# A change to a kernel

A Trainium2 kernel in Tile. Each change is traced through the code before it is run; then its result is given, and at the end why.

## The inputs

From the reference program:

~~~python
D_MODEL = 1024
BATCH = 1
SEQ = 2048
DEPTH = 1
D_MIX = D_MODEL
HEAD_DIM = 64
ATT_WIDTH = D_MIX // 2
N_Q_HEADS = ATT_WIDTH // HEAD_DIM
N_KV_HEADS = 2
Q_WIDTH = N_Q_HEADS * HEAD_DIM
KV_WIDTH = N_KV_HEADS * HEAD_DIM
HY_WIDTH = D_MIX - ATT_WIDTH
HY_ORDER = 2
IN_PROJ_WIDTH = Q_WIDTH + 2 * KV_WIDTH + (HY_ORDER + 1) * HY_WIDTH
D_FF = 4 * D_MODEL
GRID_W = 64
Q_BLOCK = 128
ROPE_THETA = 10000.0
SHORT_CONV = 3
FILTER_EMB = 33
FILTER_HIDDEN = 64
N_DIRS = 2
N_FILT = HY_ORDER * N_DIRS * HY_WIDTH
SHORT_DECAY_PCT = 0.3
LONG_DECAY_PCT = 1.5
DECAY_TARGET = 1e-2
EPS = 1e-6
kernel_name = 'hymba_attn_hyena_encoder'
~~~

The reference program's inputs, by name, type and shape:

~~~text
x: float32 [1, 2048, 1024]
norm1_g: float32 [1, 1024]
w_in: float32 [1, 1024, 2304]
q_norm_g: float32 [1, 64]
k_norm_g: float32 [1, 64]
hy_conv_w: float32 [1, 3, 1536]
hy_conv_b: float32 [1, 1536]
filt_w1: float32 [1, 33, 64]
filt_b1: float32 [1, 64]
filt_w2: float32 [1, 64, 64]
filt_b2: float32 [1, 64]
filt_w3: float32 [1, 64, 64]
filt_b3: float32 [1, 64]
filt_w4: float32 [1, 64, 2048]
filt_freq: float32 [1, 64]
filt_deltas: float32 [1, 2048]
hy_skip_d: float32 [1, 2, 512]
attn_out_g: float32 [1, 512]
hy_out_g: float32 [1, 512]
w_out: float32 [1, 1024, 1024]
norm2_g: float32 [1, 1024]
w_mlp_in: float32 [1, 1024, 4096]
w_mlp_out: float32 [1, 4096, 1024]
final_g: float32 [1024]
~~~

## The kernel

This version passes the check below. Parts that the changes do not touch are left out, as marked.

~~~python
import math
from contextlib import ExitStack
from itertools import chain, islice
import numpy as np
import concourse.bass as bass
import concourse.tile as tile
from concourse import mybir
from concourse.masks import make_identity
F32 = mybir.dt.float32
F32R = mybir.dt.float32r
I32 = mybir.dt.int32
AF = mybir.ActivationFunctionType
# ... lines 13 to 16 left out
P = 128
SEQ = 2048
DM = 1024
NT = SEQ // P
ND = DM // P
HD = 64
# ... lines 23 to 26 left out
HYW = 512
DFF = 4096
NF = DFF // 256
EPS = 1e-6
RSQRT_BITS = float(0x5F3759DF)
def f32(ap):
    return ap.bitcast(F32)
class Ctx:
    pass
def setup(tc, ctx, a):
# ... lines 37 to 40 left out
    k.dram = ctx.enter_context(tc.tile_pool(name="dram", bufs=1, space=DRAM))
# ... lines 42 to 50 left out
    k.aT_d = k.dram.tile([2, DM, SEQ], F32, name="aT_d")
    k.att_d = k.dram.tile([SEQ, QW], F32, name="att_d")
    k.h_d = k.dram.tile([SEQ, DM], F32, name="h_d")
# ... lines 54 to 59 left out
    k.h2_d = k.dram.tile([SEQ, DM], F32, name="h2_d")
    k.mo_d = k.dram.tile([7, P, 4, 512], F32, name="mo_d")
# ... lines 62 to 66 left out
def sbuf(k, name, bufs=1, **kw):
# ... lines 68 to 70 left out
        self.bufs = {**dict(single), **dict(double)}
# ... lines 72 to 82 left out
def rstd_steps(k, pool, ssq, n, width, name, got):
# ... lines 84 to 87 left out
    nc.vector.tensor_scalar(out=y[:], in0=ssq, scalar1=1.0 / n, scalar2=EPS, op0=ALU.mult, op1=ALU.add)
# ... lines 89 to 94 left out
    nc.vector.scalar_tensor_tensor(out=r[:], in0=e[:], scalar=1.5, in1=r[:], op0=ALU.add, op1=ALU.mult)
    got.append(r)
# ... lines 97 to 100 left out
def spaced(gen, n):
    for i, _ in enumerate(gen):
# ... lines 103 to 105 left out
def mixed(a, na, b, nb):
    while True:
        for gen, n, other in ((a, na, b), (b, nb, a)):
            for _ in range(n):
# ... lines 110 to 116 left out
def pump(gen, n=1):
    for _ in range(n):
# ... lines 119 to 125 left out
XL, FL = 1, 3
def qkv_proj(k, pa, ps, side):
# ... lines 128 to 141 left out
    def load_w(c0, c1):
        for d in range(ND):
            raw = pa.tile([P, c1 - c0], F32, name=f"wraw{c0}", bufs=2)
            nc.sync.dma_start(out=raw[:], in_=w_in[d * P:(d + 1) * P, c0:c1])
            nc.scalar.mul(out=wh[:, d, c0:c1], in_=raw[:], mul=k.g1[:, d:d + 1])
            nc.vector.scalar_tensor_tensor(out=wl[:, d, c0:c1], in0=raw[:], scalar=k.g1[:, d:d + 1],
                                           in1=f32(wh[:, d, c0:c1]), op0=ALU.mult, op1=ALU.subtract)
    def load_x(t):
        xt = pa.tile([P, DM], F32, name="xt", bufs=2)
        nc.sync.dma_start(out=xt[:], in_=x[t * P:(t + 1) * P, :])
        return xt
    def normed(t, xt):
        xs = pa.tile([P, DM], F32, name="xs", bufs=XL + 1)
        ssq = pa.tile([P, 1], F32, name="ssq")
        nc.scalar.activation(out=xs[:], in_=xt[:], func=AF.Square, accum_out=ssq[:])
        r = rstd_from_root(k, pa, ssq[:], DM, 1, "rstd")
        nc.scalar.mul(out=xs[:], in_=xt[:], mul=r[:])
        return xs
    def turned(t, xs):
        hi = pa.tile([P, ND, P], F32R, name="ah", bufs=2)
        lo = pa.tile([P, ND, P], F32R, name="al", bufs=2)
        for d0 in range(0, ND, 4):
# ... lines 164 to 167 left out
            nc.scalar.copy(out=hi[:, d0:d0 + 4], in_=c)
            nc.vector.tensor_sub(out=lo[:, d0:d0 + 4], in0=c, in1=f32(hi[:, d0:d0 + 4]))
        for i, part in enumerate((hi, lo)):
            nc.sync.dma_start(out=k.aT_d[i, :, t * P:(t + 1) * P].rearrange("(d p) t -> p d t", p=P), in_=f32(part[:]))
        return hi, lo
    def project(hi, lo, c0, cw):
        o = ps.get("qk", "qkv")
        for d in range(ND):
            mm3(k, o[:, :cw], hi[:, d], lo[:, d], wh[:, d, c0:c0 + cw], wl[:, d, c0:c0 + cw], d == 0, d == ND - 1)
        return o
    NH = NQ + NKV
    def taken(t, oq, okv):
        y = pa.tile([P, NH, HD], F32, name="y", bufs=2)
        nc.scalar.copy(out=y[:, :NQ], in_=oq[:].rearrange("p (h e) -> p h e", e=HD))
        nc.scalar.copy(out=y[:, NQ:], in_=okv[:, :P].rearrange("p (h e) -> p h e", e=HD))
        v = pa.tile([P, NKV, HD], F32, name="v")
        nc.scalar.copy(out=v[:], in_=okv[:, P:2 * P].rearrange("p (h e) -> p h e", e=HD))
        nc.sync.dma_start(out=k.v_d[t], in_=v[:])
        z = pa.tile([P, NH, HD], F32, name="z", bufs=2)
        nc.scalar.activation(out=z[:, :NQ], in_=oq[:].rearrange("p (h e) -> p h e", e=HD), func=AF.Square)
        nc.scalar.activation(out=z[:, NQ:], in_=okv[:, :P].rearrange("p (h e) -> p h e", e=HD), func=AF.Square)
        cs = pa.tile([P, 2, HD], F32, name="cs", bufs=2)
        nc.sync.dma_start(out=cs[:], in_=a["rope"][t * P:(t + 1) * P])
        for i, s in enumerate((slice(0, NQ), slice(NQ, NH))):
# ... lines 192 to 194 left out
        nc.gpsimd.tensor_mul(out=w[:], in0=y[:], in1=cs[:, 0:1].to_broadcast([P, NH, HD]))
        return y, z, w, cs
    def norm_rope(t, y, z, w, cs):
        ss = pa.tile([P, NH], F32, name="ss")
        nc.vector.tensor_reduce(out=ss[:], in_=z[:], axis=AX.X, op=ALU.add)
# ... lines 200 to 202 left out
        sv = cs[:, 1].rearrange("p (a b e) -> p a b e", a=2, b=2)
# ... lines 204 to 209 left out
        hl = pa.tile([P, NH, 2, HD], F32R, name="hl", bufs=FL)
        nc.scalar.copy(out=hl[:, :, 0], in_=w[:])
        nc.vector.tensor_sub(out=hl[:, :, 1], in0=w[:], in1=f32(hl[:, :, 0]))
        return hl
    def twice(hl):
        kk = pa.tile([P, NKV, 2, 2, HD], F32R, name="kk", bufs=FL - 1)
        nc.gpsimd.tensor_copy(out=kk[:, :, :, 0], in_=f32(hl[:, NQ:]))
        nc.gpsimd.tensor_copy(out=kk[:, :, 0, 1], in_=f32(hl[:, NQ:, 0]))
        nc.gpsimd.tensor_copy(out=kk[:, :, 1, 1], in_=unit[:].unsqueeze(1).to_broadcast([P, NKV, HD]))
        return hl, kk
    def finish(t, hl, kk, g):
        tp = ps.get("tq", "tq", F32R)
        for h in range(4):
            src = hl[:, 4 * g + h] if g < 2 else kk[:, h // 2, h % 2]
            nc.tensor.transpose(tp[:, h * P:(h + 1) * P], src.rearrange("p a e -> p (a e)"), k.identr[:])
        qs = pa.tile([P, 4, P], F32R, name="qs", bufs=3)
        nc.scalar.copy(out=qs[:], in_=f32(tp[:]).rearrange("p (h t) -> p h t", t=P))
        ts = slice(t * P, (t + 1) * P)
        if g < 2:
            dst = k.q_d[4 * g:4 * g + 4, :, ts].rearrange("h p t -> p h t")
        else:
            dst = k.k_d[:, :, :, ts].rearrange("h a p t -> p (h a) t")
        nc.sync.dma_start(out=dst, in_=f32(qs[:]))
    xt, xs, aT, yz, hl = {}, {}, {}, {}, {}
# ... lines 234 to 242 left out
    for i in range(-1 - XL, NT + FL):
# ... lines 244 to 249 left out
        if ending:
            finish(e, *hl[e], 0)
        if 1 < i < NT:
            oq[i] = project(*aT[i], 0, QW)
        if ending:
            finish(e, *hl[e], 1)
        if 0 <= i + 1 < NT:
            aT[i + 1] = turned(i + 1, xs.pop(i + 1))
        if 0 <= i + XL + 1 < NT:
            xs[i + XL + 1] = normed(i + XL + 1, xt.pop(i + XL + 1))
# ... lines 260 to 262 left out
        if ending:
            finish(e, *hl.pop(e), 2)
        if 0 <= i < NT:
            okv = project(*aT.pop(i), QW, 256)
        if 0 <= i - 1 < NT:
            hl[i - 1] = twice(norm_rope(i - 1, *yz.pop(i - 1)))
        if 0 <= i < NT:
            yz[i] = taken(i, oq.pop(i), okv)
    pump(side, 10 ** 6)
def u_proj(k, pu, ps):
# ... lines 273 to 275 left out
    H, NB = 512, 4
# ... lines 277 to 288 left out
    def load_w(b, ct):
# ... lines 290 to 296 left out
        def split():
            for d in range(ND):
                nc.scalar.mul(out=w[:, 0, d], in_=raw[:, d], mul=k.g1[:, d:d + 1])
                if d in UW_VEC:
                    nc.vector.scalar_tensor_tensor(out=w[:, 1, d], in0=raw[:, d], scalar=k.g1[:, d:d + 1],
                                                   in1=f32(w[:, 0, d]), op0=ALU.mult, op1=ALU.subtract)
                else:
                    nc.gpsimd.tensor_mul(out=raw[:, d], in0=raw[:, d], in1=k.g1[:, d:d + 1].to_broadcast([P, P]))
                    nc.gpsimd.tensor_sub(out=w[:, 1, d], in0=raw[:, d], in1=f32(w[:, 0, d]))
                yield
            nc.sync.dma_start(out=k.uw_d[ct], in_=f32(w[:]))
            yield
        return w, split()
    nw, rest = load_w(0, 0)
    aT = [load_a(0, d) for d in range(ND)]
    for _ in rest:
        yield
    for b in range(NB):
        last = b == NB - 1
        for ct in range(nct):
# ... lines 317 to 335 left out
            nc.scalar.copy(out=u[:, lead:lead + H], in_=o[:])
# ... lines 337 to 343 left out
            nc.scalar.activation(out=y[:, :n], in_=u[:, 1:n + 1], func=AF.Identity,
                                 bias=cb[:, ct:ct + 1], scale=cw[:, 1, ct:ct + 1])
            yield
            for tap in (0, 2):
                nc.vector.scalar_tensor_tensor(out=y[:, :n], in0=u[:, tap:tap + n], scalar=cw[:, tap, ct:ct + 1],
                                               in1=y[:, :n], op0=ALU.mult, op1=ALU.add)
            nc.sync.dma_start(out=k.u_d[ct * P:(ct + 1) * P, t0:t0 + n], in_=y[:, :n])
def load_k(k, pool, kv, b, bufs):
    c = []
    for part in range(2):
        t = pool.tile([P, 512], F32R, name="kt", bufs=bufs)
        k.nc.sync.dma_start(out=f32(t[:]), in_=k.k_d[kv, part, :, b * 512:(b + 1) * 512])
        c.append(t)
# ... lines 357 to 365 left out
def load_v(k, pool, half):
    v = pool.tile([P, NT // 2, NKV, HD], F32, name="vt", bufs=1)
    t0 = half * NT // 2
    k.nc.sync.dma_start(out=v[:], in_=k.v_d[t0:t0 + NT // 2].rearrange("t p h e -> p t h e"))
    return v
def attention(k, a1, ps, side):
# ... lines 372 to 393 left out
    def shift(u):
        s = ps.get("sc", "sh")
        nc.tensor.matmul(s[:], ones[:], u.diag[:].rearrange("p h t -> p (h t)"), start=True, stop=True)
        nc.scalar.copy(out=u.q2[HD:], in_=s[HD:].rearrange("p (h t) -> p h t", t=P))
    def weights(u, j):
        s = ps.get("st", "st")
        b, c = j // 4, slice(j % 4 * P, (j % 4 + 1) * P)
        hi, lo = kt[u.kv, b]
        nc.tensor.matmul(s[:], lo[:, c], u.q2[:].rearrange("p h t -> p (h t)"), start=True, stop=False)
        nc.tensor.matmul(s[:], hi[:, c], u.q[:].rearrange("p h t -> p (h t)"), start=False, stop=True)
# ... lines 404 to 410 left out
        else:
            u.os = [a1.tile([P, 512], F32, name="os", bufs=OSB) for i in range(2)]
            for i in range(2):
                rows = slice(i * HD, (i + 1) * HD)
                nc.gpsimd.tensor_add(out=u.os[i][HD:], in0=u.sum[rows], in1=p[rows])
        return u, j, p
    def weighted(u, j, p):
        if j == 0:
            u.o = ps.get("o", "o")
        cols = slice(j % 2 * HD, (j % 2 + 1) * HD)
        nc.tensor.matmul(u.o[cols], vt[j // 8][:, j % 8, u.kv], p[:], start=j < 2, stop=j > 13)
        if j == 15:
            for i in range(2):
                nc.scalar.copy(out=u.os[i][:HD], in_=u.o[i * HD:(i + 1) * HD])
# ... lines 425 to 437 left out
    def begin(n):
        u = Ctx()
        u.kv, u.t = n // NT, n % NT
        u.q, u.q2 = qs.pop(n)
        if n + 1 < NKV * NT:
            qs[n + 1] = load_q(k, n + 1)
        if n == 0:
            vt.append(load_v(k, a1, 1))
# ... lines 446 to 456 left out
    for step in range(-AHEAD, total + FIN + 1):
        if 0 <= step < total:
            hold.append(weights(units[step // 16], step % 16))
# ... lines 460 to 462 left out
        if i < total:
            if i % 16 == 0:
                units.append(begin(i // 16))
# ... lines 466 to 493 left out
NOP = 8
NRAW = 4
def mix_weights(k, pool, part):
    nc, a = k.nc, k.a
    wo, raws = [], []
    for c in range(4):
        r0 = (4 * part + c) * P
        raw = pool.tile([P, DM], F32, name="oraw", tag="raw", bufs=NRAW)
        (nc.scalar if part else nc.sync).dma_start(out=raw[:], in_=a["w_out"][0, r0:r0 + P, :])
        raws.append(raw)
    yield
    for c, raw in enumerate(raws):
        g = k.go[:, 4 * part + c:4 * part + c + 1]
        hi, lo = (k.wa.tile([P, DM], F32R, name="wo", tag="op", bufs=NOP) for _ in range(2))
        nc.scalar.mul(out=hi[:], in_=raw[:], mul=g)
        nc.vector.scalar_tensor_tensor(out=lo[:], in0=raw[:], scalar=g, in1=f32(hi[:]),
                                       op0=ALU.mult, op1=ALU.subtract)
        wo.append((hi, lo))
# ... lines 512 to 524 left out
def operand_parts(k, src):
    hi = k.wa.tile([P, 4, P], F32R, name="oh", bufs=2)
    lo = k.wa.tile([P, 4, P], F32R, name="ol", bufs=2)
    k.nc.scalar.copy(out=hi[:], in_=src)
    k.nc.vector.tensor_sub(out=lo[:], in0=src, in1=f32(hi[:]))
    return hi, lo
def att_operands(k, ps, t, got):
# ... lines 532 to 537 left out
    ssq = k.wa.tile([P, 16], F32, name="assq", bufs=2)[:, :1]
    nc.scalar.activation(out=sq[:].rearrange("p c t -> p (c t)"), in_=ax[:], func=AF.Square, accum_out=ssq)
# ... lines 540 to 543 left out
    got.extend(operand_parts(k, tp[:].rearrange("p (c t) -> p c t", t=P)))
    yield from rstd_steps(k, k.wa, ssq, QW, 1, "ar", got)
def hy_load(k, n, t):
    first = n < 2
    parts = []
    for i in range(2):
        name = "mx" if n % 3 == 2 else ("oh", "ol")[i]
        p = k.wa.tile([P, 4, P], F32R, name=name, bufs=2)
        src = k.zp_d[i, :, t * P:(t + 1) * P].rearrange("(c p) t -> p c t", p=P)
        for c in range(4 if first else 1):
            cs = slice(c, c + 1) if first else slice(0, 4)
            k.nc.sync.dma_start(out=f32(p[:, cs]), in_=src[:, cs])
        parts.append(p)
    return parts
def project(k, ps, j, h, wo, hi, lo, r):
    d = ps.get("s", "op")
    js = slice(j * 512, (j + 1) * 512)
    for c in range(4):
        mm3(k, d[:], hi[:, c], lo[:, c], wo[c][0][:, js], wo[c][1][:, js], c == 0, c == 3)
        yield
    k.nc.vector.scalar_tensor_tensor(out=h, in0=d[:], scalar=r[:], in1=h, op0=ALU.mult, op1=ALU.add)
def att_part(k, pool, ps, ts):
    nc, x = k.nc, k.a["x"][0]
    ops = []
    yield from att_operands(k, ps, ts[0], ops)
    for i, t in enumerate(ts):
        nxt = []
        steps = att_operands(k, ps, ts[i + 1], nxt) if i + 1 < len(ts) else iter(())
        for j in range(2):
            at = slice(t * P, (t + 1) * P), slice(j * 512, (j + 1) * 512)
            h = pool.tile([P, 512], F32, name="h", bufs=HB)
            nc.sync.dma_start(out=h[:], in_=x[at])
            for _ in project(k, ps, j, h[:], k.wo0, *ops):
                pump(steps)
                yield
            nc.sync.dma_start(out=k.h_d[at], in_=h[:])
        ops = nxt
CYCLE = (5, 1), (1, 0), (2, 0), (3, 1), (6, 0), (4, 1), (7, 0)
USES = 1, 2, 6, 7, 5, 3, 4
def products(n):
    return [(i - back, p) for i in range(n + 1) for p, back in CYCLE if 0 <= i - back < n]
def left_sums(engine, s1, s2, s3, s4, a11, a12, a21, a22):
    engine.tensor_add(out=s1, in0=a21, in1=a22)
    engine.tensor_sub(out=s2, in0=s1, in1=a11)
    engine.tensor_sub(out=s3, in0=a11, in1=a21)
    engine.tensor_sub(out=s4, in0=a12, in1=s2)
def right_sums(engine, t1, t2, t3, b11, b12, b22):
    engine.tensor_sub(out=t1, in0=b12, in1=b11)
    engine.tensor_sub(out=t2, in0=b22, in1=t1)
    engine.tensor_sub(out=t3, in0=b22, in1=b12)
M_SLOT = {1: 0, 2: 1, 3: 3, 4: 6, 5: 4, 6: 5, 7: 2}
def mix(k, mo, pool, ps, wo, mlp):
    nc, a = k.nc, k.a
    g2 = pool.tile([P, ND], F32, name="g2", bufs=1)
    nc.scalar.dma_start(out=g2[:], in_=a["norm2_g"][0].rearrange("(d p) -> p d", p=P), allow_slow_non_contiguous=True)
    k.mh, k.ml = ([mo.tile([P, 4, 512], F32R, name=f"m{part}{i}", bufs=1) for i in range(7)] for part in "hl")
    order = [(half, i, s) for half in range(2) for i in range(4) for s in range(2)]
    tiles = [8 * half + 4 * s + i for half, i, s in order]
    hr, = k.hr
# ... lines 603 to 611 stand in the diff
        if u.d is None:
            u.d = [ps.get("s", "op") for _ in range(2)]
        js = slice(j * 512, (j + 1) * 512)
        for c in cs:
            mm3(k, u.d[j][:], u.parts[0][:, c], u.parts[1][:, c], wo[c][0][:, js], wo[c][1][:, js], c == 0, c == 3)
    def added(u, j):
# ... lines 618 to 643 stand in the diff
            for d in range(4):
                nc.tensor.transpose(u.tp[:, c, d * P:(d + 1) * P], u.m[:, (4 * c + d) * P:(4 * c + d + 1) * P],
# ... lines 646 to 651 stand in the diff
            k.sb = pool.tile([P, 5, 4, P], F32, name="sb", bufs=1)
        b = k.sb if s else k.sa
        for c in range(2):
# ... lines 655 to 682 stand in the diff
        u = queue.pop(0)
        if n + 2 < NT:
            queue.append(load(n + 2))
        if n == NT - 2:
            next(mlp)
        if n == 0:
            v = queue[0]
            for w in (u, v):
                for j in range(2):
                    products(w, j, (0, 1, 2))
            for j in range(2):
                products(u, j, (3,))
        elif n == 1:
            for j in range(2):
                products(u, j, (3,))
        elif n < NT - 1:
            for j in range(2):
                products(u, j, range(4))
        else:
            for c in range(4):
                for j in range(2):
# ... lines 704 to 711 stand in the diff
            turned(old)
# ... lines 713 to 732 stand in the diff
    NB = 2 * DFF // 256
    raws, sums, ops, blk = {}, {}, {}, {}
    k.mi = None
    def load(n):
        raws[n] = []
        for i in range(2):
            raw = mo.tile([P, ND, P], F32, name="w1raw", tag="raw", bufs=NRAW)
            f0 = n % (NB // 2) * 256 + i * P
            nc.sync.dma_start(out=raw[:], in_=a["w_mlp_in"][0, :, f0:f0 + P].rearrange("(d p) f -> p d f", p=P))
            raws[n].append(raw)
    def prepare(n, p):
        if p == 6 and n == 0:
            load(1)
        if p == 1:
            q = {f"{r + 1}{c + 1}": raws[n][r][:, 4 * c:4 * c + 4] for r in range(2) for c in range(2)}
            sums[n] = {1: q["11"], 2: q["12"], 4: q["22"], 0: q}
        if p == 6:
            t = [k.mi.tile([P, 4, P], F32, name=f"ws{i}", bufs=1 + (i == 3))[:] for i in range(4)]
            q = sums[n][0]
            left_sums(nc.gpsimd if n else nc.vector, *t, q["11"], q["12"], q["21"], q["22"])
            sums[n].update({3: t[3], 5: t[0], 6: t[1], 7: t[2]})
        op = k.wa.tile([P, 2, 4, P], F32R, name="wop", tag="op", bufs=NOP)
        nc.scalar.copy(out=op[:, 0], in_=sums[n][p])
        nc.vector.tensor_sub(out=op[:, 1], in0=sums[n][p], in1=f32(op[:, 0]))
        ops[n, p] = op
        if p == 4 and n + 2 < NB:
            load(n + 2)
    def right(p):
        j = M_SLOT[p]
        nc.sync.dma_start(out=f32(k.ml[j][:]), in_=k.mo_d[j])
        nc.scalar.copy(out=k.mh[j][:], in_=f32(k.ml[j][:]))
        nc.vector.tensor_sub(out=k.ml[j][:], in0=f32(k.ml[j][:]), in1=f32(k.mh[j][:]))
    def tile(name, bufs):
        return k.mi.tile([P, 512], F32, name=name, bufs=bufs)
    def extra(name, tag, bufs):
        return k.wa.tile([P, 512], F32, name=name, tag=tag, bufs=bufs)
    def add(x, u, name="r", bufs=4, t=None):
        t = t or tile(name, bufs)
        nc.vector.tensor_add(out=t[:], in0=x, in1=u[:])
        return t
    def keep(n, p, t):
        half, f = n // (NB // 2), n % (NB // 2)
        nc.sync.dma_start(out=k.H_d[p - 1, f, half], in_=t[:])
    def square(t, vector):
        if vector:
            nc.vector.scalar_tensor_tensor(out=t[:], in0=t[:], scalar=0.0, in1=t[:], op0=ALU.max, op1=ALU.mult)
        else:
            nc.scalar.activation(out=t[:], in_=t[:], func=AF.Relu)
            nc.gpsimd.tensor_mul(out=t[:], in0=t[:], in1=t[:])
    def bank(p):
        return ps.get("x", "g")[:, 0] if p in (7, 3) else ps.get("s", "g")[:]
    def product(n, p):
        op, j, g = ops.pop((n, p)), M_SLOT[p], bank(p)
        for c in range(4):
            mm3(k, g, op[:, 0, c], op[:, 1, c], k.mh[j][:, c], k.ml[j][:, c], c == 0, c == 3)
        return g
    load(0)
    yield
    seq = products(NB)
    early = []
    for x in seq[:2]:
        prepare(*x)
        early.append(product(*x))
# ... lines 796 to 798 left out
    for i, (n, p) in enumerate(seq):
# ... lines 800 to 806 left out
        if p == 1:
            b.p1 = tile("sn", 2)
            nc.scalar.copy(out=b.p1[:], in_=g)
        elif p == 2:
            b.a11 = add(g, b.p1, t=extra("a11", "mx", 2))
            square(b.a11, True)
            keep(n, 1, b.a11)
        elif p == 6:
            b.u2 = add(g, b.p1, "u2", 1)
        elif p == 7:
            b.g7 = g
            b.v = add(g, b.u2)
        elif p == 5:
            b.u4 = add(g, b.u2, "u4", 1)
            b.a22 = add(b.g7, b.u4)
            square(b.a22, True)
            keep(n, 4, b.a22)
        elif p == 3:
            b.a21 = add(g, b.u4)
# ... lines 826 to 828 left out
            keep(n, 5, b.s1)
            nc.gpsimd.tensor_sub(out=b.s2[:], in0=b.s1[:], in1=b.a11[:])
            keep(n, 6, b.s2)
            nc.gpsimd.tensor_sub(out=b.a21[:], in0=b.a11[:], in1=b.a21[:])
            keep(n, 7, b.a21)
        elif p == 4:
            nc.vector.tensor_add(out=b.v[:], in0=g, in1=b.v[:])
            square(b.v, False)
            keep(n, 2, b.v)
            s4 = extra("s4", "sq", 1)
            nc.gpsimd.tensor_sub(out=s4[:], in0=b.v[:], in1=b.s2[:])
            keep(n, 3, s4)
OUT_ORDER = 1, 6, 7, 4, 2, 5, 3
def mlp_out(k, pool, ps):
# ... lines 843 to 846 left out
    for t in range(8):
        hs[0, t] = pool.tile([P, DM], F32, name="hs0", bufs=8)
    k.gf = pool.tile([P, DM], F32, name="gf", bufs=1)
    held = {"o": [pool.tile([P, DM], F32, name="o", bufs=4)], "wr": [], "ah": [], "x": [], "bh": [], "ar": []}
    def get(name, shape, bufs, dtype=F32):
        if held[name]:
            return held[name].pop()
# ... lines 854 to 858 left out
    def parts_h():
        return get("ah", [P, 2, DM], 3, F32R)
    def parts_w():
        return get("bh", [P, 2, 512], 3, F32R)
    def raw_h():
        return get("ar", [P, DM], 3)
    for name, new in ("wr", raw_w), ("ah", parts_h):
        held[name] = [new()]
    for t in range(8):
        hs[1, t] = pool.tile([P, DM], F32, name="hs1", bufs=8)
# ... lines 869 to 894 left out
    def split_w(out, src):
        nc.scalar.copy(out=out[0], in_=src)
        nc.vector.tensor_sub(out=out[1], in0=src, in1=f32(out[0]))
    def prepare(i):
        p, f = steps[i]
        raw = hraw.pop(i)
        hops[i] = h = parts_h()
        if i:
            nc.scalar.copy(out=h[:, 0], in_=raw[:])
# ... lines 904 to 908 left out
        elif p == 6:
            nc.gpsimd.tensor_sub(out=x2[f][:], in0=x2[f][:], in1=wraw.pop(i)[:])
# ... lines 911 to 915 left out
        else:
            b11, src = wraw.pop(i)
            nc.gpsimd.tensor_sub(out=src[:], in0=src[:], in1=b11[:])
# ... lines 919 to 921 left out
        if not i:
            for g in range(2):
                s = slice(g * 512, (g + 1) * 512)
                nc.scalar.copy(out=h[:, 0, s], in_=raw[:, s])
# ... lines 926 to 930 left out
    def load_hs(s, t):
        r0 = t // 4 * DM + s * 512 + t % 4 * P
        nc.sync.dma_start(out=hs[s, t][:], in_=k.h2_d[r0:r0 + P, :])
    def done(p, t, y):
        def add(engine, s, c, x):
            h = hs[s, t][:, c * 512:(c + 1) * 512]
            engine.tensor_add(out=h, in0=x[:], in1=h)
        if p == 1:
            if t % 2 == 0:
                pair = get("o", [P, DM], 4)
                u[t], u[t + 1] = pair[:, :512], pair[:, 512:]
            nc.scalar.copy(out=u[t][:], in_=y[:])
            add(nc.gpsimd, 0, 0, u[t])
        elif p in (6, 7):
            nc.vector.tensor_add(out=u[t][:], in0=y[:], in1=u[t][:])
            add(nc.gpsimd, p - 6, 1, u[t])
            if p == 7:
                add(nc.gpsimd, 1, 0, u[t])
        else:
            for s, c in {4: [(1, 0)], 2: [(0, 0)], 5: [(1, 1), (0, 1)], 3: [(0, 1)]}[p]:
                add(nc.vector, s, c, y)
    def final(s, t):
        h = hs[s, t]
        o = get("o", [P, DM], 4)
        ssq = pool.tile([P, 1], F32, name="fs", bufs=2)
        nc.scalar.activation(out=o[:], in_=h[:], func=AF.Square, accum_out=ssq[:])
        r = rstd_from_root(k, pool, ssq[:], DM, 1, "rf")
        nc.vector.scalar_tensor_tensor(out=o[:], in0=h[:], scalar=r[:], in1=k.gf[:], op0=ALU.mult, op1=ALU.mult)
        r0 = t // 4 * DM + s * 512 + t % 4 * P
# ... lines 960 to 964 left out
    nc.sync.dma_start(out=k.gf[:], in_=a["final_g"].unsqueeze(0).to_broadcast([P, DM]))
    for i, (p, f) in enumerate(steps):
# ... lines 967 to 974 left out
        h = hops.pop(i)
# ... lines 976 to 993 left out
def sin_argument(k, pool, ps, bias, freq):
# ... lines 995 to 997 left out
    nc.vector.tensor_scalar(out=x[:], in0=ps, scalar1=bias, scalar2=freq, op0=ALU.add, op1=ALU.mult)
    nc.vector.tensor_scalar(out=n[:], in0=x[:], scalar1=1.0 / (2.0 * math.pi), scalar2=MAGIC,
                            op0=ALU.mult, op1=ALU.add)
    nc.vector.tensor_scalar(out=n[:], in0=n[:], scalar1=MAGIC, scalar2=None, op0=ALU.subtract)
    for c in TWO_PI:
        nc.vector.scalar_tensor_tensor(out=x[:], in0=n[:], scalar=-c, in1=x[:], op0=ALU.mult, op1=ALU.add)
# ... lines 1004 to 1006 left out
def filter_hidden(k, f1, ps):
# ... lines 1008 to 1016 left out
    for i in range(2):
        h = slice(i * H, (i + 1) * H)
# ... lines 1019 to 1035 left out
    for b in range(4):
        z = f1.tile([66, 512], F32, name="z", bufs=2)
        nc.sync.dma_start(out=z[:], in_=a["zT"][:, b * 512:(b + 1) * 512])
        args.append(argument(w1[:], z[:], fb[:, 0:1]))
# ... lines 1040 to 1042 left out
    for b in range(4):
        args.append(argument(w2[:], hid[b][:], fb[:, 1:2]))
        yield
    hid = sines(args)
    for b0 in range(0, 4, 2):
        args = []
        for b in (b0, b0 + 1):
            for i in range(2):
                args.append(argument(w3[:, i], hid[b][:], fb[:, 2:3]))
                yield
        for n, h3 in enumerate(sines(args)):
            b, i = b0 + n // 2, n % 2
            s = slice(b * 512, (b + 1) * 512)
            nc.scalar.copy(out=k.hc[:, i, s], in_=h3[:])
            nc.vector.tensor_sub(out=k.hc[H:, i, s], in0=h3[H:], in1=f32(k.hc[H:, i, s]))
def filter_taps(k, f1, ps):
# ... lines 1059 to 1061 left out
    for c in range(4):
# ... lines 1063 to 1065 left out
        nc.scalar.copy(out=w4h[:, c], in_=w4[:])
# ... lines 1067 to 1078 left out
    for b in range(4):
        s = slice(b * 512, (b + 1) * 512)
        for i in range(2):
            tr = f1.tile([P, 512], F32, name="tr", bufs=2)
            nc.sync.dma_start(out=tr[:], in_=a["trow"][i:i + 1, s].to_broadcast([P, 512]))
            for o in range(2):
                for ct in range(4):
                    ci = o * 8 + i * 4 + ct
                    cs = slice(ct * P, (ct + 1) * P)
                    ex = f1.tile([P, 512], F32, name="ex", bufs=2)
                    nc.scalar.activation(out=ex[:], in_=tr[:], func=AF.Exp, scale=dn[:, ci:ci + 1])
                    d = ps.get("u", "ft")
                    for part, w in enumerate((w4h, w4l)):
                        nc.tensor.matmul(d[:], w[:, o * 2 + i, cs], k.hc[:, i, s], start=part == 0, stop=part == 1)
# ... lines 1093 to 1098 left out
                    nc.sync.dma_start(out=k.taps_d[o, cs, i * SEQ + b * 512:i * SEQ + (b + 1) * 512], in_=tp[:])
                    nc.scalar.activation(out=ex[:], in_=tp[:], func=AF.Abs,
                                         accum_out=ab[:, o, ct, 4 * i + b:4 * i + b + 1])
                    yield
    total = f1.tile([P, 2, 4], F32, name="total")
    nc.vector.tensor_reduce(out=total[:], in_=ab[:], axis=AX.X, op=ALU.add)
# ... lines 1105 to 1117 left out
class Tables:
    def __init__(self, k, pool, half):
        self.k, self.pool, self.half = k, pool, half
        self.keys = [*EDGES, *range(1, 16)]
        self.ready = {}
        for _ in EDGES:
            self.ahead()
    def ahead(self):
        if not self.keys:
            return
        nc, half, k1 = self.k.nc, self.half, self.keys.pop(0)
        if k1 in EDGES:
            t = self.pool.tile([P, 2, P], F32, name=f"te{half}", bufs=2)
            nc.sync.dma_start(out=t[:], in_=self.k.a["dft_edges"][half, k1 // 16])
        else:
            t = self.pool.tile([P, 1, P], F32, name=f"tw{half}", bufs=TB)
            nc.sync.dma_start(out=t[:, 0], in_=self.k.a["dft_turns"][half, k1 - 1])
# ... lines 1135 to 1137 left out
class Feed:
    def __init__(self, k, name, table, src, engines, bufs, wait=0):
# ... lines 1140 to 1145 left out
        self.src = [(blocks(v), gb) for v in src for gb in range(v.shape[0] * v.shape[1] // (4 * P * P))]
# ... lines 1147 to 1150 left out
    def fill(self, fold=True):
        more = True
        while more:
            more = False
            if self.loaded < self.limit and self.loaded - self.folded < self.xb:
                view, gb = self.src[self.loaded]
                x = self.mem.tile([P, 4, P], F32, name="x", bufs=self.xb)
                self.k.nc.sync.dma_start(out=x[:], in_=view[:, 4 * gb:4 * gb + 4])
                self.x.append(x)
                self.loaded += 1
                more = True
            if fold and self.x and self.folded - self.used < self.eb - 1:
                self.e.append(self.fold(self.x.pop(0)))
                self.folded += 1
                more = True
    def fold(self, x):
        engine = self.engines[self.folded % len(self.engines)](self.k.nc)
        e = self.mem.tile([P, 4, P], F32, name="e", bufs=self.eb)
        back = x[:][:, :, ::-1][:, :, :HF]
        engine.tensor_add(out=e[:, :, :HF], in0=x[:, :, :HF], in1=back)
        engine.tensor_sub(out=e[:, :, HF:], in0=x[:, :, :HF], in1=back)
        return e
    def get(self):
        self.fill()
        self.used += 1
        return self.e.pop(0)
    def close(self):
        self.pool.__exit__(None, None, None)
def unload(k, A, s, n):
    nc = k.nc
    to = A[:, 4 * n:4 * n + 4]
    dst = to.rearrange("p g (k r c) -> p (g k) r c", r=2, c=4)
    src = s[:].rearrange("p (k r c) -> p k r c", r=2, c=4)
    copy, scale = ((nc.scalar.copy, nc.scalar.mul), (nc.vector.tensor_copy, nc.vector.tensor_scalar_mul))[n % 2]
    copy(to[:HF].rearrange("p g m -> p (g m)"), s[:HF])
    copy(dst[HF:, :, 0], src[HF:, :, 1])
    scale(dst[HF:, :, 1], src[HF:, :, 0], -1.0)
def by_freq(ap):
    return ap.rearrange("p g (f c) -> p f g c", c=4)
def fwd_dft(k, ps, tables, Af, j):
    res = []
    for i, k1 in enumerate(EDGES if j == 0 else (j,)):
        t = tables.ready.pop(k1)
# ... lines 1194 to 1197 left out
        res.append((k1, d))
# ... lines 1199 to 1202 left out
    k.feed = Feed(k, "tx", k.a["dft_taps"], [k.taps_d[0], k.taps_d[1]], FOLD, FEED_F)
def filter_dft(k, g1, ps, side):
    nc, a = k.nc, k.a
    A = g1.tile([P, P, P], F32, name="A")[:]
    Af = by_freq(A)
    rot = g1.tile([P, 17, 3], F32, name="rot")
    nc.scalar.dma_start(out=rot[:], in_=a["dft_shift"])
    for o in range(2):
        tables = Tables(k, g1, 0)
        for gb in range(32):
            s = ps.get("s", "fs")
            e = k.feed.get()
            for g in range(4):
                nc.tensor.matmul(s[:, g * P:(g + 1) * P], e[:, g], k.feed.table[:], start=True, stop=True)
            unload(k, A, s, gb)
            if o == 0 and 8 <= gb < 16 and gb % 2:
                k.wo0 = next(k.weights)
            if o == 0 and gb >= 24:
                pump(side)
        if o == 0:
            k.feed.fill()
        else:
            k.feed.close()
            k.feed = Feed(k, "ux", a["dft_data"], [k.u_d[0:HYW], k.z_d], (gps,), FEED_C, 16)
        pump(side, PUMP_F[0])
        for j in range(16):
            tables.ahead()
            for k1, d in fwd_dft(k, ps, tables, Af, j):
                f = g1.tile([P, 2, HYW], F32, name="F", bufs=3)
                nc.scalar.mul(out=f[:], in_=d[:], mul=rot[:, k1, 0:1])
                for ri in range(2):
                    nc.vector.scalar_tensor_tensor(out=f[:, ri], in0=d[:, 1 - ri], scalar=rot[:, k1, 1 + ri:2 + ri],
                                                   in1=f[:, ri], op0=ALU.mult, op1=ALU.add)
                nc.sync.dma_start(out=k.F_d[o, k1], in_=f[:])
            pump(side, PUMP_F[1])
def vec(nc):
    return nc.vector
def gps(nc):
    return nc.gpsimd
FOLD = gps, vec, gps, gps
PUMP_F = 6, 2
FB = 6
FOLD_C = 8
PUMP_C = 4, 1, 3, 1
def hy_sums(k, cz):
    nc = k.nc
    n2 = cz.tile([P, HYW // 8], F32, name="n2")
    src = k.n2_d.rearrange("(g c) -> c g", c=8)
    for c in range(8):
        nc.scalar.dma_start(out=n2[c * NT:(c + 1) * NT], in_=src[c:c + 1].to_broadcast([NT, HYW // 8]),
                            allow_slow_non_contiguous=True)
    mask = cz.tile([P, NT], F32, name="mask")
    nc.vector.tensor_reduce(out=mask[:], in_=k.ident[:].rearrange("p (c j) -> p j c", j=NT), axis=AX.X, op=ALU.add)
    sel = cz.tile([P, HYW // 8, NT], F32, name="sel")
    nc.vector.tensor_mul(out=sel[:], in0=mask[:].unsqueeze(1).to_broadcast([P, HYW // 8, NT]),
                         in1=n2[:].unsqueeze(2).to_broadcast([P, HYW // 8, NT]))
    nc.vector.memset(k.hssq[:], 0.0)
    return sel
def conv(k, o, c1, ps, side):
# ... lines 1262 to 1267 stand in the diff
        if gb == 8:
            fwd, inv = (Tables(k, c1, half) for half in range(2))
        e = k.feed.get()
        for b in range(2):
            s = ps.get("s", "cs")
            for g in range(2):
                nc.tensor.matmul(s[:, g * 256:(g + 1) * 256], e[:, 2 * b + g], k.feed.table[:], start=True, stop=True)
            unload(k, A, s, 2 * gb + b)
    k.feed.fill()
    def product(k1, d):
        F = c1.tile([P, 2, HYW], F32, name="F", bufs=FB)
        y = F[:]
        nc.sync.dma_start(out=y, in_=k.F_d[o, k1])
        t2 = c1.tile([P, 2, HYW], F32, name="t2", bufs=2)
        nc.vector.tensor_mul(out=t2[:], in0=d[:], in1=y[:, ::-1])
        return F, t2, d
    def product_sums(F, t2, d):
        y = F[:]
        nc.vector.tensor_mul(out=y, in0=d[:], in1=y)
        nc.gpsimd.tensor_sub(out=y[:, 0], in0=y[:, 0], in1=y[:, 1])
        nc.gpsimd.tensor_add(out=y[:, 1], in0=t2[:, 0], in1=t2[:, 1])
        return F
    def put(f, s):
        nc.scalar.copy(out=Af[:, f], in_=s[:].rearrange("p (g c) -> p g c", c=4))
    def inverse(j, ys):
        for i, k1 in enumerate(EDGES if j == 0 else (j,)):
            t, y = inv.ready.pop(k1), ys[i]
            if j == 0:
                s = ps.get("s", "b")
                for ri in range(2):
                    nc.tensor.matmul(s[:], t[:, ri], y[:, ri], start=ri == 0, stop=ri == 1)
                put(i, s)
                continue
            for ri in range(2):
                s = ps.get("s", "b")
                nc.tensor.matmul(s[:], t[:, 0], y[:, ri], start=True, stop=True)
                put(2 * j + ri, s)
    hold = []
    pump(side, PUMP_C[0])
    for j in range(16):
        fwd.ahead()
        if j > 1:
            inv.ahead()
        got = [product(*x) for x in fwd_dft(k, ps, fwd, Af, j)]
        hold.append((j, [product_sums(*x) for x in got]))
        if len(hold) > 2:
            inverse(*hold.pop(0))
        pump(side, PUMP_C[1])
    while hold:
        inv.ahead()
        inverse(*hold.pop(0))
        pump(side, PUMP_C[2])
    def turned(gb):
        b = c1.tile([P, 2, 512], F32, name="b", bufs=2)
        for half in range(2):
            tp = ps.get("s", "bt")
            for g in range(4):
                nc.tensor.transpose(tp[:, g * P:(g + 1) * P], A[:, (4 * gb + g) * 2 + half], k.ident[:])
            nc.scalar.copy(out=b[:, half], in_=tp[:])
        return b[:].rearrange("p h (g q m) -> p h q g m", q=2, m=HF)
    d4 = c1.tile([P, 2, 2, P], F32, name="d4")
    nc.sync.dma_start(out=d4[:], in_=a["idft"])
    if o:
# ... lines 1331 to 1340 stand in the diff
        nc.vector.tensor_add(out=k.hssq[:], in0=to[:, :NT], in1=k.hssq[:])
    nxt = turned(0)
    for gb in range(16):
        cur = nxt
        if gb < 15:
            nxt = turned(gb + 1)
        if o and gb < 11:
            pump(side, 10 ** 6 if gb == 10 else PUMP_C[3])
        both = c1.tile([P, 2, HYW], F32, name="both", tag="F", bufs=FB)
        gx, y = (both[:, i].rearrange("p (g m) -> p g m", m=P) for i in range(2))
        nc.sync.dma_start(out=gx, in_=gate[:, 4 * gb:4 * gb + 4])
        pair = ps.get("x", "yo")
        yo = pair[:, 0].rearrange("p (q g m) -> p q g m", q=2, m=HF)
# ... lines 1354 to 1360 stand in the diff
        nc.vector.tensor_add(out=y[:, :, :HF], in0=yo[:, 0], in1=odd)
        nc.vector.tensor_sub(out=y[:, :, ::-1][:, :, :HF], in0=yo[:, 0], in1=odd)
        nc.gpsimd.tensor_mul(out=gx, in0=y, in1=gx)
        if o == 0:
            nc.sync.dma_start(out=dst[0][:, 4 * gb:4 * gb + 4], in_=gx)
# ... lines 1366 to 1382 stand in the diff
    k.hr = []
    pump(rstd_steps(k, k.wa, k.hssq[:], QW, NT, "hr", k.hr), 3)
    cz_pool.__exit__(None, None, None)
def filter_positions():
    p = np.arange(SEQ)
    q = (SEQ - p) % SEQ
    return p, q
def filter_features():
    f = np.float32
    t = np.linspace(0.0, 1.0, SEQ, dtype=f)
    bands = 16
    w = (f(2.0 * math.pi) * np.arange(SEQ, dtype=f) / f(SEQ)).astype(f)
    ang = (w[:, None] * np.linspace(1e-4, bands - 1, bands, dtype=f)[None, :]).astype(f)
    z = np.concatenate([t[:, None], np.cos(ang), -np.sin(ang)], axis=-1).astype(f)
    p, q = filter_positions()
    return (np.ascontiguousarray(np.concatenate([z[p].T, z[q].T], axis=0)),
            np.ascontiguousarray(np.stack([t[p], t[q]])))
def packed(n1, k1ri):
    k1, im = (k1ri // 2, k1ri % 2) if k1ri > 1 else (16 * k1ri, 0)
    return 2.0 * np.pi * ((n1 * k1) % 32) / 32.0, im, k1
def dft_tables():
    f32 = np.float32
    fwd = np.zeros((32, 32))
    inv = np.zeros((32, 32))
    n1 = np.arange(32)
    for c in range(32):
        ang, im, k1 = packed(n1, c)
        fwd[:, c] = -np.sin(ang) if im else np.cos(ang)
        inv[c, :] = (-np.sin(ang) if im else np.cos(ang)) * ((1.0 if k1 in (0, 16) else 2.0) / 4096.0)
    taps = np.zeros((4, 32, 32, 4))
    for c in range(4):
        taps[c, :, :, c] = fwd
    data = np.zeros((8, 16, 2, 32, 4))
    for c in range(8):
        data[c, :, c // 4, :, c % 4] = fwd[:16]
    idft = np.zeros((32, 4, 2, 2, 8, 16))
    for half in range(2):
        for c in range(4):
            idft[:, c, 0, half, half * 4 + c] = inv[:, :16]
            idft[:2, c, 1, half, half * 4 + c] = -inv[:2, :16]
            idft[2::2, c, 1, half, half * 4 + c] = inv[3::2, :16]
            idft[3::2, c, 1, half, half * 4 + c] = -inv[2::2, :16]
    k1, k2 = np.arange(17)[:, None], np.arange(P)[None, :]
    ang = 2.0 * np.pi * (k1 + 32 * k2) / 4096.0
    at = (np.arange(HF) - 63.5)[:, None]
    turns = np.zeros((2, 15, P, P))
    edges = np.zeros((2, 2, P, 2, P))
    for f in range(17):
        cs, sn = np.cos(at * ang[f]), np.sin(at * ang[f])
        if f in EDGES:
            i = f // 16
            edges[0, i, :HF, 0], edges[0, i, HF:, 1] = cs, (-sn if i else sn)
            edges[1, i, :, 0, :HF], edges[1, i, :, 1, HF:] = cs.T, sn.T
        else:
            turns[0, f - 1] = np.concatenate([cs, sn])
            turns[1, f - 1] = turns[0, f - 1].T
    shift = np.stack([np.cos(63.5 * ang), np.sin(63.5 * ang), -np.sin(63.5 * ang)], -1).transpose(1, 0, 2)
    return {"dft_taps": taps.reshape(P, P).astype(f32), "dft_data": data.reshape(P, 2 * P).astype(f32),
            "idft": idft.reshape(P, 2, 2, P).astype(f32), "dft_turns": turns.astype(f32),
            "dft_edges": edges.astype(f32), "dft_shift": np.ascontiguousarray(shift.astype(f32))}
def rope_table():
    row = np.repeat(np.arange(SEQ // 64, dtype=np.float32), 64)
    col = np.tile(np.arange(64, dtype=np.float32), SEQ // 64)
    half = HD // 2
    inv = np.float32(10000.0) ** (-np.arange(0, half, 2, dtype=np.float32) / np.float32(half))
# ... lines 1448 to 1495 left out
def kernel(**inputs):
# ... lines 1497 to 1505 left out
    a["out"] = nc.dram_tensor("out", (1, SEQ, DM), F32, kind="ExternalOutput").ap()
# ... lines 1507 to 1510 left out
~~~

## The check

Each version is built for the chip and then run in the instruction-level simulator with its race detector on. The run must end, and the outputs must be finite and agree with the reference within bounds. A version can fail by a data race, a semaphore race, a deadlock, NaN or inf, wrong values, a read of memory that it has not written, or a refusal by the build. The simulator fills memory that was never written with NaN and refuses most reads of bytes that still belong to an earlier tile. Tile gives a tile its slot at its first write; tiles of one tag take their slots in the order in which the code first writes them, while other ready work may be reordered; a deadlock over slots is found when the kernel is built.

## Change 1, to the kernel above

~~~diff
--- before.py
+++ after.py
@@ -603,9 +603,9 @@
     def load(n):
         u = Ctx()
         u.n, u.t, u.order = n, tiles[n], order[n]
-        u.parts = hy_load(k, n, u.t)
         u.h = pool.tile([P, DM], F32, name="h", bufs=3)
         nc.sync.dma_start(out=u.h[:], in_=k.h_d[u.t * P:(u.t + 1) * P, :])
+        u.parts = hy_load(k, n, u.t)
         u.d = None
         return u
     def products(u, j, cs):
@@ -618,26 +618,22 @@
         js = slice(j * 512, (j + 1) * 512)
         nc.vector.scalar_tensor_tensor(out=u.h[:, js], in0=u.d[j][:], scalar=hr[:, u.t:u.t + 1], in1=u.h[:, js],
                                        op0=ALU.mult, op1=ALU.add)
-    def squared(u, j):
-        js = slice(j * 512, (j + 1) * 512)
-        nc.scalar.activation(out=u.m[:, js], in_=u.h[:, js], func=AF.Square, scale=DM ** -0.5,
-                             accum_out=u.ssq[:, j:j + 1])
+    def squared(u):
+        nc.scalar.activation(out=u.m[:], in_=u.h[:], func=AF.Square, scale=DM ** -0.5, accum_out=u.ssq[:])
     def room(u):
         u.m = mo.tile([P, DM], F32, name="m", tag="raw", bufs=NRAW)
-        u.ssq = pool.tile([P, 2], F32, name="r2s", bufs=2)
+        u.ssq = pool.tile([P, 1], F32, name="r2s", bufs=2)
     def normed(u):
         nc.sync.dma_start(out=k.h2_d[u.t * P:(u.t + 1) * P, :], in_=u.h[:])
         y, r, e = (pool.tile([P, 1], F32, name=f"r2{x}", bufs=2) for x in "yre")
-        nc.vector.tensor_scalar(out=y[:], in0=u.ssq[:, 0:1], scalar1=u.ssq[:, 1:2], scalar2=EPS,
-                                op0=ALU.add, op1=ALU.add)
+        nc.vector.tensor_scalar(out=y[:], in0=u.ssq[:], scalar1=EPS, scalar2=None, op0=ALU.add)
         nc.scalar.activation(out=e[:], in_=y[:], func=AF.Sqrt)
         nc.vector.reciprocal(out=r[:], in_=e[:])
         nc.vector.tensor_mul(out=e[:], in0=r[:], in1=r[:])
         nc.vector.scalar_tensor_tensor(out=e[:], in0=e[:], scalar=-0.5, in1=y[:], op0=ALU.mult, op1=ALU.mult)
         nc.vector.scalar_tensor_tensor(out=r[:], in0=e[:], scalar=1.5, in1=r[:], op0=ALU.add, op1=ALU.mult)
-        for j in range(2):
-            js = slice(j * 512, (j + 1) * 512)
-            nc.vector.tensor_scalar_mul(out=u.m[:, js], in0=u.h[:, js], scalar1=r[:])
+        nc.vector.tensor_scalar_mul(out=u.m[:, :512], in0=u.h[:, :512], scalar1=r[:])
+        nc.scalar.mul(out=u.m[:, 512:], in_=u.h[:, 512:], mul=r[:])
     def turned(u):
         u.tp = ps.get("x", "mt")
         for c in range(2):
@@ -646,6 +642,7 @@
                                     k.ident[:])
     def taken(u):
         half, i, s = u.order
+        cs = slice(i * P, (i + 1) * P)
         if s == 0:
             k.sa = pool.tile([P, 2, 4, P], F32, name="sa", bufs=2)
         else:
@@ -655,28 +652,33 @@
             for d in range(4):
                 nc.scalar.mul(out=b[:, c, d], in_=u.tp[:, c, d * P:(d + 1) * P], mul=g2[:, 4 * c + d:4 * c + d + 1])
         if s:
-            sums(half, i, k.sa, k.sb)
-    def sums(half, i, sa, sb):
-        cs = slice(i * P, (i + 1) * P)
-        ops = [sa[:, 0], sa[:, 1], sb[:, 0], sb[:, 1], sb[:, 2], sb[:, 3], sb[:, 4]]
-        engine = nc.gpsimd if half and i == 3 else nc.vector
-        def keep(j):
-            if half:
-                nc.sync.dma_start(out=k.mo_d[j, :, :, cs], in_=ops[j])
-                return
-            nc.scalar.copy(out=k.mh[j][:, :, cs], in_=ops[j])
-            (nc.gpsimd if j in MIX_POOL else nc.vector).tensor_sub(out=k.ml[j][:, :, cs], in0=ops[j],
-                                                                   in1=f32(k.mh[j][:, :, cs]))
-        jobs.append(lambda: engine.tensor_sub(out=sb[:, 2], in0=sb[:, 0], in1=sa[:, 0]))
-        jobs.append(lambda: engine.tensor_sub(out=sb[:, 3], in0=sb[:, 1], in1=sb[:, 2]))
-        jobs.append(lambda: engine.tensor_sub(out=sb[:, 0], in0=sb[:, 1], in1=sb[:, 0]))
-        jobs.append(lambda: engine.tensor_sub(out=sb[:, 4], in0=sa[:, 1], in1=sb[:, 3]))
-        for j in (4, 0, 5, 1, 6, 2, 3):
-            jobs.append(lambda j=j: keep(j))
-    def work(n):
-        for _ in range(min(n, len(jobs))):
-            jobs.pop(0)()
-    jobs = []
+            op = [k.sa[:, 0], k.sa[:, 1]] + [k.sb[:, j] for j in range(5)]
+            b11, b21, b12, b22, t1, t2, t4 = op
+            engine = nc.gpsimd if half and i == 3 else nc.vector
+            def keep(*js):
+                for j in js:
+                    dst = k.mo_d[j, :, :, cs] if half else f32(k.ml[j][:, :, cs])
+                    nc.sync.dma_start(out=dst, in_=op[j])
+            def sub(out, in0, in1, *js):
+                engine.tensor_sub(out=out, in0=in0, in1=in1)
+                keep(*js)
+            keep(0, 1)
+            sums.append(lambda: sub(t1, b12, b11, 4))
+            sums.append(lambda: sub(t2, b22, t1, 5, 3))
+            sums.append(lambda: sub(b12, b22, b12, 2))
+            sums.append(lambda: sub(t4, b21, t2, 6))
+            if not half:
+                splits.extend((j, cs) for j in (0, 1, 5, 3, 4, 2, 6))
+    def add_up(n):
+        for _ in range(min(n, len(sums))):
+            sums.pop(0)()
+    def split(n):
+        for _ in range(min(n, len(splits))):
+            j, cs = splits.pop(0)
+            hi, lo = k.mh[j][:, :, cs], k.ml[j][:, :, cs]
+            nc.scalar.copy(out=hi, in_=f32(lo))
+            nc.vector.tensor_sub(out=lo, in0=f32(lo), in1=f32(hi))
+    sums, splits = [], []
     queue = [load(0), load(1)]
     old = older = None
     for n in range(NT):
@@ -704,8 +706,8 @@
                     products(u, j, (c,))
         if old:
             added(old, 1)
-            squared(old, 1)
-            work(1)
+            squared(old)
+            add_up(2)
             normed(old)
             if older:
                 taken(older)
@@ -713,20 +715,19 @@
         room(u)
         if n < NT - 1:
             added(u, 0)
-            squared(u, 0)
-            work(5)
+            split(3)
         older, old = old, u
+    split(99)
     next(mlp)
     for j in range(2):
         added(old, j)
-        squared(old, j)
+    squared(old)
+    add_up(99)
     normed(old)
     taken(older)
-    work(99)
     turned(old)
     taken(old)
-    work(99)
-MIX_POOL = 4, 5, 6
+    add_up(99)
 LEAD = 5
 def mlp_in(k, mo, ps):
     nc, a = k.nc, k.a
@@ -1262,6 +1263,8 @@
     nc, a = k.nc, k.a
     gate = blocks(k.u_d[(o + 1) * HYW:(o + 2) * HYW])
     dst = [blocks(k.zp_d[i]) for i in range(2)] if o else [blocks(k.z_d)]
+    if o:
+        sel = hy_sums(k, c1)
     A = c1.tile([P, P, P], F32, name="A")[:]
     Af = by_freq(A)
     for gb in range(16):
@@ -1331,10 +1334,15 @@
         k.feed.close()
         cz_pool = sbuf(k, "cz", side="right")
         cz = cz_pool.__enter__()
-        sel = hy_sums(k, cz)
         weights = mix_weights(k, cz, 1)
         next(weights)
-    squares = []
+    squares, made = [], None
+    def parts(gb, z, z2, hl):
+        nc.scalar.activation(out=z2, in_=z, func=AF.Square)
+        squares.append((gb, z2))
+        nc.vector.tensor_sub(out=hl[:, 1], in0=z, in1=f32(hl[:, 0]))
+        for i in range(2):
+            nc.sync.dma_start(out=dst[i][:, 4 * gb:4 * gb + 4], in_=f32(hl[:, i]))
     def ssq_add(to, gb, z2):
         for g in range(4):
             nc.tensor.matmul(to[:, :NT], z2[:, g], sel[:, 4 * gb + g], start=g == 0, stop=g == 3)
@@ -1354,7 +1362,7 @@
         for q in range(2):
             for half in range(2):
                 nc.tensor.matmul(yo[:, q], d4[:, q, half], cur[:, half, q], start=half == 0, stop=half == 1)
-        if len(squares) > 1:
+        if squares:
             ssq_add(pair[:, 1], *squares.pop(0))
         odd = c1.tile([P, 2, HYW], F32, name="odd", tag="t2", bufs=2)[:, 0, :4 * HF].rearrange("p (g m) -> p g m", m=HF)
         nc.scalar.copy(out=odd, in_=yo[:, 1])
@@ -1366,17 +1374,16 @@
             k.feed.limit += 1
             k.feed.fill(gb >= FOLD_C)
             continue
-        nc.scalar.activation(out=y, in_=gx, func=AF.Square)
-        squares.append((gb, y))
-        hl = cz.tile([P, 2, 4, P], F32R, name="zp", bufs=2)
+        hl = cz.tile([P, 2, 4, P], F32R, name="zp", bufs=3)
         nc.gpsimd.tensor_copy(out=hl[:, 0], in_=gx)
-        nc.vector.tensor_sub(out=hl[:, 1], in0=gx, in1=f32(hl[:, 0]))
-        for i in range(2):
-            nc.sync.dma_start(out=dst[i][:, 4 * gb:4 * gb + 4], in_=f32(hl[:, i]))
+        if made:
+            parts(*made)
+        made = gb, gx, y, hl
         if gb > 10:
             k.wo1 = next(weights, None) or k.wo1
     if not o:
         return
+    parts(*made)
     pair = ps.get("x", "yo")
     for i, x in enumerate(squares):
         ssq_add(pair[:, i], *x)
~~~

### Trace

1. The diff in order.
 - `load`: the `h` tile and its DMA now come before `hy_load`.
 - `squared`: one [P,1024] Square with `accum_out=u.ssq`, where `u.ssq` shrinks from [P,2] to [P,1].
 - `normed`: `y` is ssq + EPS. The second half of `u.m` is scaled on ScalarE.
 - `taken`: it now issues DMAs of `op[j]` into `f32(k.ml[j])` (half 0) or `k.mo_d` (half 1). It queues four lambdas in `sums` and seven `(j, cs)` pairs in `splits`.
 - `add_up` and `split` replace `work`. `split` reads `k.ml[j]`, writes `k.mh[j]`, then rewrites `k.ml[j]`.
 - Main loop: `add_up(2)` sits before `normed(old)`, `split(3)` at the loop end and `split(99)` before `next(mlp)`.
 - `conv`: `hy_sums` moves to pool `c1` at the start of o=1. `zp` goes to 3 buffers. The square, the subtraction and the stores are deferred one trip through `made`, and the pop condition becomes `if squares`.

2. `load`. The `h` and part tiles have different tags, so the first-write order inside each tag is unchanged: `h` per n, and `oh`/`ol`/`mx` per n. This closes.

3. `squared` and `normed`. The old sum was two halves of `Square(DM**-0.5 * h)` added together, and the new one is the whole row. `u.m` [P,1024] is first written by the Square in the following trip, after `room(u)`. At the n=NT-1 trip `room(u)` runs, then `added(old,0)` and `added(old,1)` follow, then `squared(old)`. In a middle trip, `added(u,0)` ran in the trip before and `added(old,1)` just before the Square. Both halves of `h` are therefore complete. `tensor_scalar` with one scalar and `scalar2=None` has the same form as in `sin_argument`. `nc.scalar.mul` with a [P,1] `r` matches `normed` in `qkv_proj`. Both operands are in SBUF. Nothing is wrong here.

4. Index map in `taken`. `op` = [sa0, sa1, sb0, sb1, sb2, sb3, sb4], so b11=0, b21=1, b12=2, b22=3, t1=4, t2=5, t4=6. The four subtractions match the old jobs:
 - t1 = b12-b11
 - t2 = b22-t1
 - b12 = b22-b12
 - t4 = b21-t2

 The `keep` calls are (0,1) at once, then 4, then (5,3), then 2, then 6. All seven slots get a DMA. The arithmetic is complete, so the remaining matter is when each DMA is written relative to its split.

5. Does every `split(j)` come after `keep(j)` in the code? The splits order is 0, 1, 5, 3, 4, 2, 6. Trips by hand:
 - n=0: no `old`; `split(3)` on an empty list.
 - n=1: old=u0, no `older`; splits empty.
 - n=2: older=u0, `taken(u0)`, order (0,0,0), s=0, so it only fills `k.sa`.
 - n=3: `add_up(2)` runs first with `sums` empty. Then `taken(u1)`, order (0,0,1), s=1: `keep(0,1)` issues the DMAs to `k.ml[0]` and `k.ml[1]`, `sums` gets four lambdas and `splits` gets seven pairs. `turned(u2)` and `room(u3)` follow, and n < 15, so `added(u3,0)` and `split(3)` run.

 `split(3)` pops (0), (1) and (5). For j=5 it executes `nc.scalar.copy(out=hi, in_=f32(lo))` with lo = `k.ml[5][:, :, 0:128]`.

6. Who has written `k.ml[5]` by then? The tile `ml5` comes from `mo.tile(..., bufs=1)` with no memset in any printed line. Its only half-0 writer is `keep(5,3)` inside the second lambda, first run by `add_up(2)` at n=4. Even `t2` itself is uncomputed at n=3. `right` loads `k.ml` too, but it belongs to the MLP generator, whose first `next` comes at n=14. The read at n=3 is therefore the first access to the tile. Tile orders accesses as the code gives them, so no wait can place a later DMA before this copy.

7. A correction possibility: `splits` might hold earlier entries that push j=5 to a later trip. At n=3 this is the first s=1 unit, so the list was empty, and `split(3)` takes exactly the first three.

8. Next trip, n=4: `add_up(2)` runs t1 with keep(4), then t2 with keep(5,3). `split(3)` pops 3, 4 and 2, but keep(2) is in the third lambda, run at n=5. So j=2 is also read unwritten. At n=5, `add_up(2)` runs keep(2) and keep(6). `taken(u3)` adds the next seven, and `split(3)` pops 6, 0 and 1; slot 6 is written in time. The later DMAs to slots 5 and 2 would also overwrite the split low parts with raw sums, so values would be wrong besides.

9. `conv`, `made` and `squares`. At gb=1 `parts(0)` runs, and at gb=2 square 0 is popped. At gb=15, 13 is popped and 14 appended; `parts(15)` follows, leaving two for `pair[:, 0]` and `pair[:, 1]`. The tile `both` of gb-2 is last read in trip gb, needing 3 of FB=6. `zp` needs 2 of 3. The lag of `ssq_add` is the same two trips as before. Sound.

10. `hy_sums` in `c1`. `sel` takes 64*16*4 = 4096 B, `n2` 256 B and `mask` 64 B. `cz` loses those 4416 B and gains 4096 B for the third `zp`. `c1` grows by 4416 B while the feed is still open, and the total is not formable from the printed lines. The writer of `k.n2_d` is left out.

11. Ranking. The unwritten read of `k.ml[5]` at n=3 is certain on every schedule, as the code itself traces the read before any write. The overwritten splits would come later. The `c1` space is only a possibility. The expected first failure is a read of never-written memory, and NaN would be its consequence if it were let through.

Verdict before the run: it reads memory that it has not written, or goes out of bounds (chance of passing: 3 in 100).

### Result

The version read memory that it had not written, or went out of bounds.

~~~text
RuntimeError: Attempt to read data for sbuf tensor ml5_15988 (id: 2370) accessed memory that's potentially conflicting with
  - t2_15281 (line 1284, 
~~~

## Trying a fix

Step 6 found this fault. The message's `ml5_15988` (id 2370) is the unwritten `k.ml[5]`; `t2_15281` and line 1284 belong to an earlier tile on those bytes. The message is cut there. Slot 2 in step 8 needs the same cure: queue each split when `keep` issues its DMA.

~~~diff
--- before.py
+++ after.py
@@ -660,4 +660,6 @@
                     dst = k.mo_d[j, :, :, cs] if half else f32(k.ml[j][:, :, cs])
                     nc.sync.dma_start(out=dst, in_=op[j])
+                    if not half:
+                        splits.append((j, cs))
             def sub(out, in0, in1, *js):
                 engine.tensor_sub(out=out, in0=in0, in1=in1)
@@ -668,6 +670,4 @@
             sums.append(lambda: sub(b12, b22, b12, 2))
             sums.append(lambda: sub(t4, b21, t2, 6))
-            if not half:
-                splits.extend((j, cs) for j in (0, 1, 5, 3, 4, 2, 6))
     def add_up(n):
         for _ in range(min(n, len(sums))):
~~~

Every split now follows its own DMA in code order, so Tile can order the pair. The trip at n=3 splits two slots, those at n=4 to 11 three each, and n=12 the last two of 28. That is before `next(mlp)` at n=14 and well before its products. The remaining risk is a second fault hidden by the first, in the later values or in `hy_sums`; the build has already accepted the allocation. Chance of passing: 88 in 100.

The patched version passed the check.

The pass confirms the order of each store and its split; it was not run on a chip. The patch cures the fault and adds no order beyond what the data needs: a pair is queued in `keep` after its DMA. It gives up only the listed pop order, now 0, 1, 4, 5, 3, 2, 6; `split(99)` has nothing to pop with or without the patch. All 28 half-0 stores go through `keep`, so no other place needs mending.

## Why change 1 failed

The rule is in the code: `split` reads `k.ml[j]` before it rewrites it, so `keep(j)` must have issued that slot's DMA first. Tile keeps the order in which the code writes two accesses that conflict and cannot bring a later DMA forward.

The kernel before the change split from `ops[j]` and never read `k.ml` there. A chip would be harmed: the program itself puts the copy before the DMA, so stale bytes become operands, and the later DMA puts the raw sum over the low part (not run).

The trace in hindsight. Steps 5 and 6 decided it, with the right slot and trip.

Step 6, "Its only half-0 writer is `keep(5,3)`": `split` also writes that slot through `nc.vector.tensor_sub(out=lo, ...)`, though only after its own read. Step 11, "a read of never-written memory": the tile was unwritten, but the message shows its bytes had belonged to an earlier `t2`. A read let through would find what was left there, so the NaN that step 11 expects does not follow.

Step 8's early read of slot 2 at n=4 and the overwritten low parts have the same cause; the patched version has neither. Its `conv` is unchanged, so the space doubt of step 10 closes: both versions built. The `k.n2_d` doubt rested on left-out lines; the passing run raised no objection.

To carry over. When a change splits one job into a deferred producer queue and a separate consumer queue, run both queues by hand for the first trips and check that each entry's write is issued before its entry can be popped.
